# A change to a kernel

A Trainium2 kernel in Tile. Each change is traced through the code before it is run; then its result is given, and at the end why.

## The inputs

From the reference program:

~~~python
D_MODEL = 1024
BATCH = 1
SEQ = 1024
DEPTH = 1
CHUNK = 64
D_POOL = D_MODEL // 2
POOL_WINDOWS = (2, 4, 8, 16)
POOL_GROUPS = len(POOL_WINDOWS)
POOL_GC = D_POOL // POOL_GROUPS
D_MLSTM = D_MODEL // 2
N_HEADS = 4
HEAD_DIM = D_MLSTM // N_HEADS
CONV_K = 4
N_GROUPS = 4
EXPERTS_PER_GROUP = 8
N_EXPERTS = N_GROUPS * EXPERTS_PER_GROUP
TOP_K = 2
D_EXPERT = D_MODEL // 2
MOE_BLOCK = 128
EPS = 1e-6
SPLIT_SIZES = (D_POOL, D_MLSTM, D_MLSTM, D_MLSTM, D_MLSTM, N_HEADS, N_HEADS, D_MODEL, D_MODEL)
N_IN = sum(SPLIT_SIZES)
kernel_name = "hybrid_pool_mlstm_hmoe_block"
_drawn_inputs = setup_inputs
def setup_inputs(seed: int = 0) -> dict:
    key = jax.random.key(seed)
    ks = jax.random.split(key, 24)
    nrm = jax.random.normal
    f32 = jnp.float32
    x = nrm(ks[0], (BATCH, SEQ, D_MODEL), f32)
    g_mix = 1.0 + 0.1 * nrm(ks[1], (DEPTH, D_MODEL), f32)
    w_in = nrm(ks[2], (DEPTH, D_MODEL, N_IN), f32) * D_MODEL ** -0.5
    b_i = 0.1 * nrm(ks[3], (DEPTH, N_HEADS), f32)
    b_f = jnp.linspace(3.0, 6.0, N_HEADS, dtype=f32)[None] + 0.1 * nrm(ks[4], (DEPTH, N_HEADS), f32)
    b_if = jnp.concatenate([b_i, b_f], axis=-1)
    conv_q = nrm(ks[5], (DEPTH, CONV_K, D_MLSTM), f32) * CONV_K ** -0.5
    conv_k = nrm(ks[6], (DEPTH, CONV_K, D_MLSTM), f32) * CONV_K ** -0.5
    g_head = 1.0 + 0.1 * nrm(ks[7], (DEPTH, D_MLSTM), f32)
    w_pool = nrm(ks[8], (DEPTH, POOL_GROUPS, POOL_GC, POOL_GC), f32) * POOL_GC ** -0.5
    pool_scale = 1.0 + 0.1 * nrm(ks[9], (DEPTH, D_POOL), f32)
    w_br_a = nrm(ks[10], (DEPTH, D_POOL, D_MODEL), f32) * D_POOL ** -0.5
    w_br_b = nrm(ks[11], (DEPTH, D_MLSTM, D_MODEL), f32) * D_MLSTM ** -0.5
    w_out = nrm(ks[12], (DEPTH, D_MODEL, D_MODEL), f32) * D_MODEL ** -0.5
    g_ffn = 1.0 + 0.1 * nrm(ks[13], (DEPTH, D_MODEL), f32)
    w_rg = nrm(ks[14], (DEPTH, D_MODEL, N_GROUPS), f32) * D_MODEL ** -0.5
    b_rg = 0.01 * nrm(ks[15], (DEPTH, N_GROUPS), f32)
    w_re = nrm(ks[16], (DEPTH, D_MODEL, N_EXPERTS), f32) * D_MODEL ** -0.5
    b_re = 0.01 * nrm(ks[17], (DEPTH, N_EXPERTS), f32)
    w_e_gate = nrm(ks[18], (DEPTH, N_EXPERTS, D_MODEL, D_EXPERT), f32) * D_MODEL ** -0.5
    w_e_up = nrm(ks[19], (DEPTH, N_EXPERTS, D_MODEL, D_EXPERT), f32) * D_MODEL ** -0.5
    w_e_down = nrm(ks[20], (DEPTH, N_EXPERTS, D_EXPERT, D_MODEL), f32) * D_EXPERT ** -0.5
    g_final = 1.0 + 0.1 * nrm(ks[21], (D_MODEL,), f32)
    return {"x": x, "g_mix": g_mix, "w_in": w_in, "b_if": b_if, "conv_q": conv_q,
            "conv_k": conv_k, "g_head": g_head, "w_pool": w_pool, "pool_scale": pool_scale,
            "w_br_a": w_br_a, "w_br_b": w_br_b, "w_out": w_out, "g_ffn": g_ffn,
            "w_rg": w_rg, "b_rg": b_rg, "w_re": w_re, "b_re": b_re, "w_e_gate": w_e_gate,
            "w_e_up": w_e_up, "w_e_down": w_e_down, "g_final": g_final}
def setup_inputs(seed=0):
    import zlib
    import numpy as np
    out = dict(_drawn_inputs(seed))
    spreads = {}
    factors = {'b_rg': 42.114, 'b_re': 6.237}
    for name, (base, spread) in spreads.items():
        noise = np.random.default_rng([zlib.crc32(name.encode()), seed]).standard_normal(out[name].shape)
        drawn = base * np.exp(spread * noise) if base else spread * noise
        out[name] = __import__('jax').numpy.asarray(drawn.astype(out[name].dtype))
    for name, factor in factors.items():
        out[name] = (out[name] * factor).astype(out[name].dtype)
    return out
~~~

## The kernel

This version passes the check below. Parts that the changes do not touch are left out, as marked.

~~~python
from collections import deque
from contextlib import ExitStack
import concourse.bass as bass
import concourse.tile as tile
from concourse import mybir
from concourse.bass import ds
from concourse.masks import make_identity
from concourse._compat import with_exitstack
F32 = mybir.dt.float32
F32R = mybir.dt.float32r
BF = mybir.dt.bfloat16
I32 = mybir.dt.int32
U32 = mybir.dt.uint32
AF = mybir.ActivationFunctionType
OP = mybir.AluOpType
AX = mybir.AxisListType
P = 128
S = 1024
D = 1024
KT = D // P
TT = S // P
HS = 512
TH = HS // P
# ... lines 24 to 26 left out
NE = 32
NG = 4
EG = 8
FE = 512
# ... lines 31 to 33 left out
C_U, C_Q, C_K, C_V, C_O, C_I, C_F, C_GA, C_GB = 0, 512, 1024, 1536, 2048, 2560, 2564, 2568, 3592
# ... lines 35 to 39 left out
):
    nc = tc.nc
    PSUM = bass.MemoryType.PSUM
    xf = x.rearrange("b s d -> (b s) d")
    of = out.rearrange("b s d -> (b s) d")
# ... lines 45 to 47 left out
    cp = ctx.enter_context(tc.tile_pool(name="cp", bufs=1))
    dram = ctx.enter_context(tc.tile_pool(name="dram", bufs=1, space=bass.MemoryType.DRAM))
    xtd = dram.tile([S, D], F32, name="xtd")
    x1d = dram.tile([HS, D], F32, name="x1d")
    yd = dram.tile([2 * S, D], F32, name="yd")
    def bcast(row, n):
        return bass.AP(tensor=row.tensor, offset=row.offset, ap=[[0, P], [1, n]])
    identf = cp.tile([P, P], F32, name="identf")
# ... lines 56 to 59 left out
    gates = cp.tile([P, TT, 2], F32, name="gates")
# ... lines 61 to 65 left out
    cd = dn.enter_context(tc.tile_pool(name="cd", bufs=1))
    sm = dn.enter_context(tc.tile_pool(name="sm", bufs=2))
    wp = dn.enter_context(tc.tile_pool(name="wp", bufs=2))
    bxs = ctx.enter_context(ExitStack())
    rp = ctx.enter_context(tc.tile_pool(name="rp", bufs=2, side="right"))
# ... lines 71 to 74 left out
    ph = phs.enter_context(tc.tile_pool(name="ph", bufs=1, side="right"))
    pp = dn.enter_context(tc.tile_pool(name="pp", bufs=1, space=PSUM))
    st = {"tk": 0, "every": 4}
    def blk(shape, dt, name):
        return b8.tile(shape, dt, name=name, tag="b8")
    def bl2(shape, dt, name):
        return rp.tile(shape, dt, name=name, tag="b2")
    def blx(shape, dt, name):
        return bx.tile(shape, dt, name=name, tag="bx")
    def t2(shape, dt, name):
        return pt.tile(shape, dt, name=name, tag="t2", bufs=6)
    def t4(t, shape, name, pool=rp, tag="t4"):
        if t % 2 == 0:
            st[tag + name] = pool.tile([P, 2] + shape[1:], F32, name=f"{name}{t}", tag=tag)
        return st[tag + name][:, t % 2]
    def acc(shape, name):
        return pp.tile(shape, F32, name=name, tag="acc", bufs=4)
    def mps(shape, name):
        return pp.tile(shape, F32, name=name, tag="mps", bufs=4)
# ... lines 94 to 96 left out
    raw0 = [wp.tile([P, 4, 256], F32, name=f"raw0{kh}", tag="raw", bufs=3) for kh in range(2)]
# ... lines 98 to 164 left out
    enc = cd.tile([P, TT, 2, 3, NE], BF, name="enc")
# ... lines 166 to 171 left out
    def m2(shape, name):
        return ph.tile(shape, F32, name=name, tag="m2", bufs=5)
    def rsqrt(out_ap, v, shape, pool_name, fast=False, explog=False):
# ... lines 175 to 191 left out
    def split(hi, lo, src, eng=nc.vector):
        nc.scalar.activation(hi, src, AF.Copy)
        eng.tensor_tensor(lo, src, hi.bitcast(F32), op=OP.subtract)
    def wpiece(src, shape, name, raw=None, eng=nc.vector):
        if raw is None:
            raw = wp.tile([P] + shape, F32, name=name + "r", tag="raw", bufs=3)
# ... lines 198 to 210 left out
    queue = deque()
# ... lines 212 to 224 left out
    man.enter_context(tc.manual_schedule(engines={mybir.EngineType.PE}))
    def p0(hf, t):
# ... lines 227 to 238 left out
            xt = wp.tile([P, D], F32, name=f"x{g}", tag="raw", bufs=3)
            nc.sync.dma_start(xt, xf[g * P:(g + 1) * P])
        xn = t4(t, [P, D], f"xn{hf}")
        ss = sm.tile([P, 1], F32, name=f"ss{g}", tag="ss")
        nc.scalar.activation(xn, xt, AF.Square, accum_out=ss)
        rs = sm.tile([P, 1], F32, name=f"rs{g}", tag="rs")
# ... lines 245 to 263 left out
    def p0t(hf, t):
        g = hf * TH + t
        xn = st["xn", t]
        for i in range(2):
            tp = mps([P, 4, P], f"htp{g}{i}")
            for k in range(4):
                kk = 4 * i + k
                nc.tensor.transpose(tp[:, k, :], xn[:, kk * P:(kk + 1) * P], identf)
            split(st["hh", hf][i][:, :, t * P:(t + 1) * P], st["hl", hf][i][:, :, t * P:(t + 1) * P], tp)
    def zT(hf, o, piece, mid=()):
        wh, wl = piece
        hh, hl = st["hh", hf], st["hl", hf]
# ... lines 276 to 281 left out
    def u_if(hf):
        raw = ph.tile([P, KT, 8], F32, name=f"ifr{hf}", tag="ifr", bufs=1)
# ... lines 284 to 301 left out
        nc.scalar.activation(e_s, e_s, AF.Exp, scale=-1.0)
# ... lines 303 to 372 left out
    def u_vo(hf, n, ch, lead=False):
# ... lines 374 to 380 left out
        hh, hl = st.get(("hh", hf)), st.get(("hl", hf))
        o = [acc([P, 2, 256], f"vo{hf}{n}{ch}{i}") for i in range(2)]
        def part(kh, t, piece):
            wh, wl = piece
# ... lines 385 to 390 left out
        if lead:
            pcs = []
            for t in range(TH):
# ... lines 394 to 398 left out
                if t == 0:
                    hh, hl = st["hh", hf], st["hl", hf]
# ... lines 401 to 407 left out
        else:
            for kh in range(2):
                piece = wpiece(vo_src(n, ch, kh), [4, 256], f"wv{hf}{n}{ch}{kh}")
# ... lines 411 to 501 left out
        sb = ph.tile([P, H, 6], F32, name=f"st{g}", tag="st", bufs=2)
# ... lines 503 to 535 left out
    def u_u(hf, g):
# ... lines 537 to 546 left out
        for lv in range(g + 1):
            sh = 1 << lv
# ... lines 549 to 561 left out
    def u_po(hf, g):
# ... lines 563 to 567 left out
        nc.scalar.activation(plh[:, g, :], po, AF.Copy, scale=psc)
        nc.vector.scalar_tensor_tensor(pll[:, g, :], po, psc, plh[:, g, :].bitcast(F32), op0=OP.mult, op1=OP.subtract)
    def branch(o, piece, j, sh, sl):
        wh, wl = piece
        for k in (3, 2, 1, 0):
            mm3(o, wh[:, k, j * P:(j + 1) * P], wl[:, k, j * P:(j + 1) * P], sh[:, k, :], sl[:, k, :], k == 3, k == 0)
# ... lines 574 to 576 left out
    def u_ga(hf, c):
# ... lines 578 to 580 left out
        zp = wcol(w_in, C_GA + c * P, KT, f"wga{hf}{c}")
        if c % 2 == 0:
            st["bp"] = brpiece(w_br_a, c // 2, f"wa{hf}{c}")
        zT(hf, o, zp, [(1, (u_po, hf, 1)), (6, (u_po, hf, 0))] if c == 0 else ())
        th = t2([P, HS], F32, f"tga{hf}{c}")
        nc.scalar.activation(th, o, AF.Tanh, scale=0.5)
        yo = acc([P, HS], f"ya{hf}{c}")
        branch(yo, st["bp"], c % 2, st["plh"], st["pll"])
        nc.vector.scalar_tensor_tensor(st["ma", c // 4][:, c % 4, :], th, 1.0, yo, op0=OP.add, op1=OP.mult)
    def u_gb(hf, c):
# ... lines 591 to 593 left out
        o = acc([P, HS], f"gb{hf}{c}")
        zp = wcol(w_in, C_GB + c * P, KT, f"wgb{hf}{c}")
        if c % 2 == 0:
            st["bp"] = brpiece(w_br_b, c // 2, f"wb{hf}{c}")
        zT(hf, o, zp)
        th = t2([P, HS], F32, f"tgb{hf}{c}")
        nc.scalar.activation(th, o, AF.Tanh, scale=0.5)
        if c == 0:
            flush()
        yo = acc([P, HS], f"yb{hf}{c}")
        branch(yo, st["bp"], c % 2, st["hmh"], st["hml"])
        mt = t2([P, HS], F32, f"mt{hf}{c}")
# ... lines 606 to 613 stand in the diff
        if hf == 0:
            nc.sync.dma_start(wr[:, :, 0:NG], w_rg[0].rearrange("(k p) c -> p k c", p=P))
            nc.sync.dma_start(wr[:, :, NG:], w_re[0].rearrange("(k p) c -> p k c", p=P))
            nc.sync.dma_start(brb[:, 0:NG], bcast(b_rg[0], NG))
# ... lines 618 to 625 stand in the diff
        st["x1p", hf] = x1p
        st["x1", hf] = [x1p[t // 2][:, t % 2, :] for t in range(TH)]
        for t in range(TH):
            g = hf * TH + t
            nc.sync.dma_start(st["x1", hf][t], xf[g * P:(g + 1) * P])
        st["ssq"] = sm.tile([P, TH, 2], F32, name=f"ssq{hf}", tag="ssq", bufs=1)
    def finish(hf, t, ch, o):
        g = hf * TH + t
        x1 = st["x1", hf][t]
        xs = x1[:, ch * 512:(ch + 1) * 512]
        nc.vector.scalar_tensor_tensor(xs, o, 0.5, xs, op0=OP.mult, op1=OP.add)
        sq = sm.tile([P, 512], BF, name=f"fsq{g}{ch}", tag="fsq", bufs=1)
        nc.scalar.activation(sq, xs, AF.Square, accum_out=st["ssq"][:, t, ch:ch + 1])
        if ch == 1 and hf == 0:
            nc.sync.dma_start(x1d[g * P:(g + 1) * P], x1)
    def rt_tr(hf, t, k2):
        g = hf * TH + t
        if k2 == 0:
            if not hf:
                st["xT", t] = t4(t, [P, KT, P], f"xqT{hf}")
            elif t == 1:
                st["xT", t] = wp.tile([P, KT, P], F32, name=f"xqT{g}", tag="raw", bufs=3)
            else:
                st["xT", t] = cd.tile([P, KT, P], F32, name=f"xqT{g}", tag="gb", bufs=2)
        tp = mps([P, 4, P], f"xtp{g}{k2}")
# ... lines 651 to 661 stand in the diff
    def wo_piece(hf, ch, kk, n=0):
        return wpiece(wo_src(ch, kk), [2, 512], f"wo{hf}{ch}{kk}{n}")
    def wo_mm(hf, ch, kk, piece, t, first, last):
        if first:
            st["oo", t] = acc([P, 512], f"wo{hf}{ch}{t}")
        wh, wl = piece
        ts = slice(t * P, (t + 1) * P)
        for k in range(2):
            k8 = 2 * kk + k
            mm3(st["oo", t], st["mgh", k8 // 4][:, k8 % 4, ts], st["mgl", k8 // 4][:, k8 % 4, ts],
                wh[:, k, :], wl[:, k, :], first and k == 0, last and k == 1)
# ... lines 673 to 676 left out
    def b3(ap, shape):
        return ap.to_broadcast(shape)
    def drain(*gens):
        gens = list(gens)
        while gens:
            for g in list(gens):
                if next(g, g) is g:
                    gens.remove(g)
    def rt_rs(gr):
        hf, t0, n = gr
        ssq = st["ssq"]
        rv = sm.tile([P, n], F32, name=f"frv{hf}{t0}", tag=f"frv{hf * t0}", bufs=1)
        nc.vector.tensor_tensor(rv, ssq[:, t0:t0 + n, 0], ssq[:, t0:t0 + n, 1], op=OP.add)
        nc.vector.tensor_scalar(rv, rv, 1.0 / D, EPS, op0=OP.mult, op1=OP.add)
        rs = sm.tile([P, n], F32, name=f"frs{hf}{t0}", tag=f"frs{hf * t0}", bufs=1)
        rsqrt(rs, rv, [P, n], f"fn{hf}{t0}", explog=False)
        for t in range(n):
            st["rs", t0 + t] = rs[:, t:t + 1]
    def rt_rs1(t):
# ... lines 696 to 698 left out
        st["rs", t] = y
        nc.vector.tensor_scalar(v, ssq[:, t, 1:2], st["ssq0"], 1.0 / D, op0=OP.add, op1=OP.mult)
        nc.vector.tensor_scalar(vh, ssq[:, t, 1:2], st["ssq0"], -0.5 / D, op0=OP.add, op1=OP.mult)
# ... lines 702 to 710 left out
    def half_tile(gr, shape, dt, name):
        hf, t0, n = gr
# ... lines 713 to 715 left out
    def rt_top(gr):
        hf, t0, n = gr
        hg = slice(hf * TH + t0, hf * TH + t0 + n)
# ... lines 719 to 723 left out
            nc.vector.scalar_tensor_tensor(lg[:, t, 4:], lp[:, t, :], st["rs", t0 + t], brb, op0=OP.mult, op1=OP.add)
# ... lines 725 to 744 left out
        yield
        e8 = half_tile(gr, [8], F32, "e8")
        ei = half_tile(gr, [8], U32, "ei")
        for t in range(n):
            nc.vector.max(e8[:, t, :], el[:, t, :])
        yield
        for t in range(n):
            nc.vector.max_index(ei[:, t, :], e8[:, t, :], el[:, t, :])
        yield
        ef = half_tile(gr, [2], F32, "ef")
        nc.vector.tensor_copy(ef, ei[:, :, 0:2])
        yield
        nc.vector.tensor_tensor(eids[:, hg, 0:1], ef[:, :, 0:1], ef[:, :, 1:2], op=OP.min)
        nc.vector.tensor_tensor(eids[:, hg, 1:2], ef[:, :, 0:1], ef[:, :, 1:2], op=OP.max)
        yield
        eh = half_tile(gr, [2, NE], BF, "eh")
        nc.vector.tensor_tensor(eh, b3(iotaf[:, None, None, 0:NE], [P, n, 2, NE]), b3(eids[:, hg, :, None], [P, n, 2, NE]),
                                op=OP.is_equal)
        yield
        both = half_tile(gr, [NE], BF, "both")
        nc.vector.tensor_tensor(both, eh[:, :, 0, :], eh[:, :, 1, :], op=OP.add)
        st["rt", t0] = (lg, g8, e8, ef, eh, both)
    def rt_rank_mm(gr):
        hf, t0, n = gr
        both = st["rt", t0][5]
        rp = mps([P, n, NE], f"rp{hf}{t0}")
# ... lines 771 to 775 left out
        st["rp", t0] = rp
    def rt_enc(gr, act=False):
        hf, t0, n = gr
        hg = slice(hf * TH + t0, hf * TH + t0 + n)
        eh, both = st["rt", t0][4:]
        if act:
            nc.scalar.activation(enc[:, hg, :, 0, :], eh, AF.Copy, scale=pcol)
            nc.scalar.activation(enc[:, hg, :, 2, :], eh, AF.Copy, scale=float((hf * TH + t0 + 1) * P))
            nc.scalar.activation(enc[:, hg, 1, 1, :], eh[:, :, 1, :], AF.Copy)
            return
        nc.vector.tensor_scalar(enc[:, hg, :, 0, :], eh, pcol, None, op0=OP.mult)
        nc.vector.tensor_tensor(enc[:, hg, :, 2, :], eh, b3(tp1[:, hg, None, None], [P, n, 2, NE]), op=OP.mult)
        nc.vector.tensor_copy(enc[:, hg, 1, 1, :], eh[:, :, 1, :])
    def rt_prev(gr):
        hf, t0, n = gr
        for t in range(n):
            nc.vector.tensor_tensor(prevsum, prevsum, st["rt", t0][5][:, t, :], op=OP.add)
            yield
    def rt_rank(gr):
        hf, t0, n = gr
        hg = slice(hf * TH + t0, hf * TH + t0 + n)
        eh = st["rt", t0][4]
        rj = half_tile(gr, [2, NE], F32, "rj")
        nc.vector.tensor_tensor(rj, eh, b3(st["rp", t0][:, :, None, :], [P, n, 2, NE]), op=OP.mult)
        yield
        nc.vector.reduce_sum(ranks[:, hg, :], rj, axis=AX.X)
# ... lines 802 to 825 stand in the diff
        ng = sm.tile([P, TH, 4], F32, name=f"ng{hf}", tag="ng", bufs=1)
        ge = sm.tile([P, TH, NG], F32, name=f"ge{hf}", tag="ge", bufs=1)
        q = [ng[:, :, i:i + 1] for i in range(4)]
        eng = nc.gpsimd if hf else nc.vector
# ... lines 830 to 843 left out
        eng.tensor_tensor(gates[:, hg, 0:1], q[0], q[1], op=OP.add)
        eng.tensor_tensor(gates[:, hg, 1:2], q[2], gates[:, hg, 0:1], op=OP.subtract)
    RING = (("t4", 2, 0), ("b2", 1, 0), ("r0", 3, 1), ("b2", 1, 0), ("r1", 6, 1), ("b8", 4, 2))
    ring = [(tag, pool) for tag, n, pool in RING for _ in range(n)]
    RA = len(ring)
    raws = {}
    EORD = [g * EG + i for i in range(EG) for g in range(NG)]
    order = []
# ... lines 852 to 856 left out
    where = {ec: n for n, ec in enumerate(order)}
    def rawslot(n, shape, name):
        tag, pool = ring[n % RA]
        pool = rp if pool == 0 else b8 if pool == 2 else r0 if tag == "r0" else r1
        return pool.tile(shape, F32, name=name, tag=tag, bufs=2 if pool is rp else dict((a, b) for a, b, _ in RING)[tag])
    def load(n, q=nc.sync):
        p_, c = order[n]
        e = EORD[p_]
        if c < 4:
            w = w_gate if c < 2 else w_up
            srcap = w[e, (c % 2) * 512:(c % 2) * 512 + 512, :].rearrange("(p k) f -> p k f", k=4)
            raws[n] = raws.get(n) or rawslot(n, [P, 4, FE], f"rw{n}")
        else:
            srcap = w_down[e, (c - 4) * 256:(c - 4) * 256 + 256, :].rearrange("(p k) f -> p k f", k=2)
            raws[n] = raws.get(n) or rawslot(n, [P, 4, FE], f"rw{n}")
        dst_ = raws[n] if c < 4 else raws[n].rearrange("p a b -> p (a b)").rearrange("p (a b) -> p a b", a=2)
        q.dma_start(dst_, srcap)
    def run(*calls):
        for c in calls:
            c[0](*c[1:])
    for hf in range(2):
# ... lines 878 to 892 left out
        else:
            drain(chain)
        if hf:
            gr = (0, 0, TH)
# ... lines 897 to 899 left out
            def rank0():
                rt_rank_mm(gr)
                rt_enc(gr)
                drain(rt_rank(gr))
                drain(rt_prev(gr))
            bg((rt_rs, gr), (lambda: drain(rt_top(gr)),), (rt_xq, gr, 0), (rt_xq, gr, 1), (rt_xq, gr, 2), (rank0,), (rt_xq, gr, 3),
# ... lines 906 to 926 left out
        bg((ml_c, hf, 2), (ml_h, hf, 3), (run,), (run,), (ml_c, hf, 3))
        run(*[(u_u, hf, g) for g in (3, 2, 1, 0)])
        for c in range(KT):
            u_ga(hf, c)
        for c in range(KT):
            u_gb(hf, c)
            if hf:
                if c == 0:
                    phs.close()
                    r0 = ctx.enter_context(tc.tile_pool(name="r0", bufs=1, side="right", reuse_waits="tile"))
                    load(0)
                    load(1)
                elif c <= 3:
                    load(c + 2)
                elif c == 5:
                    load(2)
        if hf:
            bxs.close()
            r1 = ctx.enter_context(tc.tile_pool(name="r1", bufs=1, side="right", reuse_waits="tile"))
        p4_start(hf)
        for ch in range(2):
            pcs = []
            for kk in range(4):
                pcs.append(wo_piece(hf, ch, kk))
                for t in range(TH - hf * ch):
                    wo_mm(hf, ch, kk, pcs[kk], t, kk == 0, kk == 3)
                if hf == 0 and kk % 2 == 0:
                    p0(1, 2 * ch + kk // 2)
                    p0t(1, 2 * ch + kk // 2)
                if hf and 4 * ch + kk < 7:
                    load(6 + 4 * ch + kk, nc.scalar)
    ga_, gc_, gb_ = (1, 0, 2), (1, 2, 1), (1, 3, 1)
    t = TH - 1
    wo_mm(1, 1, 2, pcs[2], t, True, False)
    wo_mm(1, 1, 3, pcs[3], t, False, False)
    rt_rs((1, 0, 3))
    pcs[0] = wo_piece(1, 1, 0, 1)
# ... lines 964 to 969 stand in the diff
    vman = ExitStack()
    vman.enter_context(tc.manual_schedule(engines={mybir.EngineType.DVE, mybir.EngineType.SP}))
# ... lines 972 to 993 stand in the diff
    def after():
# ... lines 995 to 1001 stand in the diff
        nc.vector.scalar_tensor_tensor(src, idp[:, 0, :], -float(P), f, op0=OP.add, op1=OP.add)
        nc.vector.scalar_tensor_tensor(dst, idp[:, 1, :], float(S), src, op0=OP.mult, op1=OP.add)
    rt_rank_mm(gb_)
    rt_enc(gb_, True)
    rt_gate(1)
    drain(rt_rank(gb_))
    cnp = mps([P, NE], "cnp")
    idp = mps([P, 2, NE], "idp")
    for n in range(2 * TT):
        e_ = enc[:, n // 2, n % 2]
# ... lines 1012 to 1016 left out
    decode(idp, NE, src, dst, sm.tile([P, NE], F32, name="idf", tag="idf", bufs=1))
# ... lines 1018 to 1020 left out
    nc.vector.tensor_scalar(nbi, cnp, float(P - 1), None, op0=OP.add)
# ... lines 1022 to 1029 left out
    mq = mo.enter_context(tc.tile_pool(name="mq", bufs=1, space=PSUM, reuse_waits="tile"))
    early = {}
    def mt(shape, dt, name, tag, bufs):
        if early.get(tag):
# ... lines 1034 to 1040 stand in the diff
        if tag == "xy":
            xy = ts
        elif tag in ("wlo", "whi"):
            early[tag] = ts
        else:
            ov[tag] = ts[0]
    xgs = {}
    nxy = [0]
# ... lines 1049 to 1064 stand in the diff
            xh, xl = st["x", 0]
# ... lines 1066 to 1081 stand in the diff
        n = where[ec]
        if ld and j == 0 and n + RA < 6 * NE:
            load(n + RA)
        hi = mt([P, 2, FE], F32R, f"wh{n}{j}", "whi", 3)
        lo = mt([P, 2, FE], F32R, f"wl{n}{j}", "wlo", 3)
        split(hi, lo, raws[n][:, 2 * j:2 * j + 2, :])
        return hi, lo
    def mm6(os, ah, al, piece, first, last):
        wh, wl = piece
        for i in range(2):
            nc.tensor.matmul(os[i], ah[i], wh[:, i, :], start=first[i], stop=False)
            nc.tensor.matmul(os[i], al[i], wh[:, i, :], start=False, stop=False)
        for i in range(2):
            nc.tensor.matmul(os[i], ah[i], wl[:, i, :], start=False, stop=last[i])
    def gate_up(e, n, mid=None):
        xh, xl = st["x", e]
        o = mq.tile([P, FE], F32, name=f"gu{e}{n}", tag="gu", bufs=4)
        for c in range(2):
            for j in range(2):
                kk = 4 * c + 2 * j
                mm6([o, o], [xh[:, kk + i, :] for i in range(2)], [xl[:, kk + i, :] for i in range(2)],
                    piece((e, 2 * n + c), j), (kk == 0, False), (False, kk == KT - 2))
            if mid and c == 0:
# ... lines 1105 to 1119 stand in the diff
        st["h", e] = (hh, hl)
    scat = []
    def down(e):
        hh, hl = st["h", e]
        yo = mq.tile([P, 2, FE], F32, name=f"y{e}", tag="yo", bufs=1)
# ... lines 1125 to 1136 stand in the diff
    def scatter(e, ys):
        sc = nc.gpsimd.indirect_dma_start(out=yd, out_offset=bass.IndirectOffsetOnAxis(ap=dst[:, EORD[e]:EORD[e] + 1], axis=0),
                                          in_=ys, in_offset=None, bounds_check=2 * S - 1, oob_is_err=False)
        for o_ in scat:
# ... lines 1141 to 1144 left out
    spm.enter_context(tc.manual_schedule(engines={mybir.EngineType.SP, mybir.EngineType.Pool}))
    gather(0)
# ... lines 1147 to 1149 left out
    for n in range(2):
        pre[((0, 0), n)] = piece((0, 0), n, False)
    man.close()
    with tc.For_i(0, nov, 1) as it:
        z = ov["hl"].rearrange("p a b -> p (a b)")
# ... lines 1155 to 1161 left out
        nc.vector.tensor_scalar(oe_i, ebs[0:1, 0:1], float(NE - 1), None, op0=OP.min)
# ... lines 1163 to 1165 left out
        nc.vector.tensor_scalar(ebs[:, 1:2], ebs[:, 1:2], 1.0, float(P), op0=OP.add, op1=OP.mult)
        nc.vector.tensor_scalar(em, eids, ebs[:, 0:1], None, op0=OP.is_equal)
        nc.vector.tensor_scalar(rk, ranks, ebs[:, 1:2], None, op0=OP.subtract)
        oidp = mq.tile([P, KT, P], F32, name="oidp", tag="tr", bufs=1)[:, 0, 0:2].rearrange("p (a e) -> p a e", e=1)
        for n in range(2 * TT):
# ... lines 1171 to 1175 left out
            nc.vector.tensor_scalar(en[:, 1:2], emn, float(n % 2), None, op0=OP.mult)
            nc.vector.tensor_scalar(en[:, 2:3], emn, float((n // 2 + 1) * P), None, op0=OP.mult)
# ... lines 1178 to 1180 left out
        xg = xy[2]
        nc.vector.memset(xg, 0.0)
        nc.gpsimd.indirect_dma_start(out=xg, out_offset=None, in_=xtd,
                                     in_offset=bass.IndirectOffsetOnAxis(ap=osrc[:, 0:1], axis=0),
                                     bounds_check=S - 1, oob_is_err=False)
        xT = ov["xh"]
        tp = mq.tile([P, KT, P], F32, name="otp", tag="tr", bufs=1)
        for k in range(KT):
            nc.tensor.transpose(tp[:, k, :], xg[:, k * P:(k + 1) * P], identf)
        nc.vector.tensor_copy(xT, tp)
        er = nc.sync.value_load(oe_i[0:1, 0:1], min_val=0, max_val=NE - 1)
        wts = [ov["xl"], xy[3].rearrange("p (k f) -> p k f", k=2)]
        ps = []
        nw = 0
        for n, w in ((0, w_gate), (1, w_up)):
            o = mq.tile([P, FE], F32, name=f"ogu{n}", tag="gu", bufs=4)
            for c in range(2):
                for half in range(2):
                    wt = wts[nw % len(wts)]
                    nw += 1
                    nc.sync.dma_start(wt, w[ds(er, 1), c * 512:(c + 1) * 512, :].rearrange(
                        "o (p k) f -> p (o k) f", k=4)[:, 2 * half:2 * half + 2, :])
                    for k in range(2):
                        kk = 4 * c + 2 * half + k
# ... lines 1205 to 1215 stand in the diff
        yo = [yo[:, n, :] for n in range(2)]
        for c in range(2):
            for k in range(2):
                wt = wts[nw % len(wts)]
# ... lines 1220 to 1222 left out
                for n in range(2):
                    nc.tensor.matmul(yo[n], hT[:, 2 * c + k, :], wt[:, n, :], start=c == 0 and k == 0,
                                     stop=c == 1 and k == 1)
        ys = xy[0]
        for n in range(2):
            nc.vector.tensor_copy(ys[:, n * 512:(n + 1) * 512], yo[n])
        nc.gpsimd.indirect_dma_start(out=yd, out_offset=bass.IndirectOffsetOnAxis(ap=odst[:, 0:1], axis=0),
# ... lines 1230 to 1240 stand in the diff
        t, a = g // 2, g % 2
        nc.vector.scalar_tensor_tensor(zs[t][:, a, :], zs[t][:, a, :], gates[:, g, 0:1], x1s[t][:, a, :],
                                       op0=OP.mult, op1=OP.add)
    lo_reads, low = [], [4, 5, 6, 7]
    for e in range(NE + 1):
        if e < NE:
            og = gate_up(e, 0, (htrans, e - 1) if e else None)
            glu(e, og, gate_up(e, 1, None if e else (xtrans, 1)))
            if e + 2 < NE:
                gather(e + 2)
# ... lines 1251 to 1258 left out
        if e == NE - NG + 1:
            zs = [rawslot(6 * NE + t, [P, 2, D], f"z{t}") for t in range(TH)]
            for t in (2, 3):
                y_lo(t)
            x1s = [rawslot(6 * NE + 4 + t, [P, 2, D], f"x1r{t}") for t in range(2)] + st["x1p", 1]
            for t in range(2):
                y_lo(t)
# ... lines 1266 to 1289 stand in the diff
    def zy(g):
        return zs[g // 2][:, g % 2, :], yhi[g // 2][:, g % 2, :]
    def fin_m(g):
# ... lines 1293 to 1299 stand in the diff
        nc.scalar.activation(vh[:, gs], ss[:, gs], AF.Copy, scale=-0.5 / D, bias=-0.5 * EPS)
    def fin_r(t):
        gs = slice(2 * t, 2 * t + 2)
        r, n, v = rs[:, gs], na[:, gs], vh[:, gs]
# ... lines 1304 to 1307 left out
    def fin_o(g):
        z, y = zy(g)
        nc.vector.scalar_tensor_tensor(y, zp.get(g, z), rs[:, g:g + 1], gfb, op0=OP.mult, op1=OP.mult)
    def fin_d(t, a):
        g = 2 * t + a
        nc.sync.dma_start(of[g * P:(g + 1) * P], yhi[t][:, a, :])
    fs = ctx.enter_context(ExitStack())
# ... lines 1315 to 1336 stand in the diff
            fin_d(t, a)
_INS = ['x', 'g_mix', 'w_in', 'b_if', 'conv_q', 'conv_k', 'g_head', 'w_pool', 'pool_scale', 'w_br_a', 'w_br_b',
        'w_out', 'g_ffn', 'w_rg', 'b_rg', 'w_re', 'b_re', 'w_e_gate', 'w_e_up', 'w_e_down', 'g_final']
_OUTS = [((1, 1024, 1024), 'float32')]
def kernel(**inputs):
    import numpy as _np
    import concourse.bacc as _bacc
    import concourse.tile as _tile
    from concourse import mybir as _mybir
    from concourse.bass_utils import run_bass_kernel_spmd as _run
# ... lines 1347 to 1353 stand in the diff
        dt = _mybir.dt.from_np(_np.dtype(dtype))
        args.append(nc.dram_tensor(f"out_{i}_dram", shape, dt, kind="ExternalOutput").ap())
    with _tile.TileContext(nc) as tc:
        kernel_body(tc, *args)
    r = _run(nc, [arrays], core_ids=[0])
    return r.results[0]["out_0_dram"]
~~~

## The check

Each version is built for the chip and then run in the instruction-level simulator with its race detector on. The run must end, and the outputs must be finite and agree with the reference within bounds. A version can fail by a data race, a semaphore race, a deadlock, NaN or inf, wrong values, a read of memory that it has not written, or a refusal by the build. The simulator fills memory that was never written with NaN and refuses most reads of bytes that still belong to an earlier tile. Tile gives a tile its slot at its first write; tiles of one tag take their slots in the order in which the code first writes them, while other ready work may be reordered; a deadlock over slots is found when the kernel is built.

## Change 1, to the kernel above

~~~diff
--- before.py
+++ after.py
@@ -606,8 +606,6 @@
         nc.vector.scalar_tensor_tensor(mt, th, 1.0, yo, op0=OP.add, op1=OP.mult)
         nc.vector.tensor_tensor(mt, mt, st["ma", c // 4][:, c % 4, :], op=OP.add)
         split(st["mgh", c // 4][:, c % 4, :], st["mgl", c // 4][:, c % 4, :], mt)
-    def perm(ap):
-        return ap.rearrange("p (c q k) -> p c k q", c=2, k=4)
     def p4_start(hf):
         st["gffn"] = cd.tile([P, D], F32, name=f"gffnb{hf}", tag="gb", bufs=2)
         nc.sync.dma_start(st["gffn"], bcast(g_ffn[0], D))
@@ -618,8 +616,6 @@
             nc.sync.dma_start(brb[:, NG:], bcast(b_re[0], NE))
             nc.vector.tensor_tensor(wr, wr, chn[:, 36:44][:, :, None].to_broadcast([P, KT, NG + NE]), op=OP.mult)
         if hf:
-            st["gffnp"] = cd.tile([P, D], F32, name="gffnp", tag="gb", bufs=2)
-            nc.gpsimd.tensor_copy(st["gffnp"].rearrange("p (c k q) -> p c k q", c=2, k=4), perm(st["gffn"]))
             x1p = [r1.tile([P, 2, D], F32, name=f"x1{hf}{i}") for i in range(2)]
         else:
             x1p = [bl2([P, 2, D], F32, f"x1{hf}{i}") for i in range(2)]
@@ -651,11 +647,11 @@
         for k in range(4):
             nc.tensor.transpose(tp[:, k, :], st["x1", hf][t][:, (4 * k2 + k) * P:(4 * k2 + k + 1) * P], identf)
         nc.scalar.activation(st["xT", t][:, 4 * k2:4 * k2 + 4, :], tp, AF.Copy)
-    def rt_lg(gr, t):
+    def rt_lg(gr, t, part=None):
         hf, t0, n = gr
-        if t == t0:
+        if t == t0 and part != 1:
             st["lp", t0] = pp.tile([P, n, NG + NE], F32, name=f"lp{hf}{t0}", tag="acc", bufs=4)
-        for k in range(KT):
+        for k in range(4 * (part or 0), 4 if part == 0 else KT):
             nc.tensor.matmul(st["lp", t0][:, t - t0, :], st["xT", t][:, k, :], wr[:, k, :], start=k == 0, stop=k == KT - 1)
     def wo_src(ch, kk):
         return w_out[kk * 256:(kk + 1) * 256, ch * 512:(ch + 1) * 512].rearrange("(k p) c -> p k c", p=P)
@@ -802,24 +798,12 @@
         yield
         nc.vector.tensor_tensor(ohr[:, hg], b3(iotaf[:, None, None, :], [P, n, 2, P]), b3(ranks[:, hg, :, None], [P, n, 2, P]),
                                 op=OP.is_equal)
-    def rt_xq(gr, t, pool=()):
+    def rt_xq(gr, t):
         hf = gr[0]
         g = hf * TH + t
-        xq = wp.tile([P, 2, 4, P], F32, name=f"xq{g}", tag="raw", bufs=3) if hf else t4(t, [P, 2, 4, P], f"xq{hf}")
-        x1 = st["x1", hf][t]
-        if len(pool) == 2:
-            nc.scalar.activation(xq, perm(x1), AF.Copy, scale=st["rs", t])
-            nc.gpsimd.tensor_tensor(xq, xq, st["gffnp"].rearrange("p (c k q) -> p c k q", c=2, k=4), op=OP.mult)
-        else:
-            for c in range(2):
-                if c in pool:
-                    nc.scalar.activation(xq[:, c], perm(x1)[:, c], AF.Copy, scale=st["rs", t])
-                    nc.gpsimd.tensor_tensor(xq[:, c], xq[:, c], st["gffnp"].rearrange("p (c k q) -> p c k q", c=2, k=4)[:, c],
-                                            op=OP.mult)
-                else:
-                    gp = st["gffnp"].rearrange("p (c k q) -> p c k q", c=2, k=4) if hf else perm(st["gffn"])
-                    nc.vector.scalar_tensor_tensor(xq[:, c], perm(x1)[:, c], st["rs", t], gp[:, c], op0=OP.mult, op1=OP.mult)
-        nc.sync.dma_start(xtd[g * P:(g + 1) * P], xq.rearrange("p c k q -> p (c k q)"))
+        xq = wp.tile([P, D], F32, name=f"xq{g}", tag="raw", bufs=3) if hf else t4(t, [P, D], f"xq{hf}")
+        nc.vector.scalar_tensor_tensor(xq, st["x1", hf][t], st["rs", t], st["gffn"], op0=OP.mult, op1=OP.mult)
+        nc.sync.dma_start(xtd[g * P:(g + 1) * P], xq)
     def rt_gate(hf):
         hg = slice(hf * TH, (hf + 1) * TH)
         lg, g8, e8, ef = st["lg"], st["g8"], st["e8"], st["ef"]
@@ -964,6 +948,9 @@
     pcs[1] = wo_piece(1, 1, 1, 1)
     load(13)
     load(14)
+    raws[RA - 1] = rawslot(RA - 1, [P, 4, FE], "x0")
+    x0 = raws[RA - 1].rearrange("p a b -> p (a b)")[:, 0:D]
+    nc.gpsimd.memset(x0, 0.0)
     st["f1"] = sm.tile([P, 6], F32, name="f1", tag="f1", bufs=1)
     st["ssq0"] = st["f1"][:, 0:1]
     nc.vector.tensor_scalar(st["ssq0"], st["ssq"][:, t, 0:1], D * EPS, None, op0=OP.add)
@@ -972,22 +959,25 @@
     run((rt_tr, 1, 0, 0), (rt_tr, 1, 0, 1), (rt_tr, 1, 1, 0), (rt_tr, 1, 1, 1), (rt_lg, ga_, 0))
     st["every"], st["tk"] = 1, 0
     bg((run, (rt_lg, ga_, 1), (rt_tr, 1, 2, 0)), (rt_tr, 1, 2, 1))
+    rt_xq(ga_, 0)
+    load(15)
+    rt_xq(ga_, 1)
     wo_mm(1, 1, 0, pcs[0], t, False, False)
-    rt_xq(ga_, 0, (0, 1))
-    load(15)
-    rt_xq(ga_, 1, (0, 1))
-    rt_xq(gc_, 2, (0, 1))
-    drain(rt_top(ga_))
+    top_a = rt_top(ga_)
+    for _ in range(6):
+        next(top_a)
+    rt_tr(1, t, 0)
     wo_mm(1, 1, 1, pcs[1], t, False, True)
+    drain(top_a)
     rt_lg(gc_, 2)
     rt_rank_mm(ga_)
-    run((rt_tr, 1, t, 0), (rt_tr, 1, t, 1), (rt_lg, gb_, t))
-    rt_enc(ga_)
+    rt_lg(gb_, t, 0)
+    rt_tr(1, t, 1)
+    rt_lg(gb_, t, 1)
+    rt_xq(gc_, 2)
+    rt_enc(ga_, True)
     def rs_xq():
         yield from rt_rs1(t)
-        yield
-        rt_xq(gb_, t, (1,))
-        load(16)
     drain(rs_xq(), rt_top(gc_), rt_prev(ga_))
     rt_rank_mm(gc_)
     rt_enc(gc_, True)
@@ -995,7 +985,10 @@
         yield from rt_prev(gc_)
         yield from rt_rank(ga_)
         yield from rt_rank(gc_)
-    drain(rt_top(gb_), after())
+    top_b = rt_top(gb_)
+    next(top_b)
+    rt_xq(gb_, t)
+    drain(top_b, after())
     both = st["rt", t][5]
     def decode(idp, n, src, dst, f):
         nc.vector.tensor_scalar(f, idp[:, 0, :], 0.0, BIG, op0=OP.is_equal, op1=OP.mult)
@@ -1034,7 +1027,7 @@
             return early[tag].pop(0)
         return mp.tile(shape, dt, name=name, tag=tag, bufs=bufs)
     ov = {}
-    for tag, shape, dt, bufs in (("xy", [D], F32, 4), ("xl", [2, FE], F32, 1), ("xh", [KT, P], F32, 1), ("hp", [2, 2, P], F32, 1),
+    for tag, shape, dt, bufs in (("xy", [D], F32, 4), ("xl", [2, FE], F32, 1), ("xh", [KT, P], F32, 1), ("hp", [FE], F32, 1),
                                  ("hh", [4, P], F32, 1), ("hl", [4, P], F32, 1), ("whi", [2, FE], F32R, 3),
                                  ("wlo", [2, FE], F32R, 3)):
         ts = [mp.tile([P] + shape, dt, name=f"{tag}_{n}", tag=tag, bufs=bufs) for n in range(bufs)]
@@ -1049,16 +1042,15 @@
     def next_xy():
         nxy[0] += 1
         return xy[nxy[0] % 4]
-    nc.gpsimd.memset(xy[1], 0.0)
     def gather(e):
-        xgs[e] = next_xy()
+        xgs[e] = next_xy() if e else x0
         nc.gpsimd.indirect_dma_start(out=xgs[e], out_offset=None, in_=xtd,
                                      in_offset=bass.IndirectOffsetOnAxis(ap=src[:, EORD[e]:EORD[e] + 1], axis=0),
                                      bounds_check=S - 1, oob_is_err=False)
     def xsplit(e, k2):
         xh, xl = st["x", e]
         ks = slice(4 * k2, 4 * k2 + 4)
-        split(xh[:, ks, :], xl[:, ks, :], st["xtp", e][:, ks, :])
+        split(xh[:, ks, :], xl[:, ks, :], st["xtp", e][k2])
     def xtrans(e):
         xg = xgs[e]
         if e == 1:
@@ -1066,16 +1058,21 @@
         else:
             xh = mt([P, KT, P], F32R, f"xh{e}", "xh", 1)
             xl = mt([P, KT, P], F32R, f"xl{e}", "xl", 1)
-        tp = mq.tile([P, KT, P], F32, name=f"tp{e}", tag="tr", bufs=1)
-        st["x", e], st["xtp", e] = (xh, xl), tp
+        st["x", e] = (xh, xl)
+        if e < 2:
+            tp = [mq.tile([P, KT, P], F32, name=f"tp{e}{k2}", tag="yo" if k2 else "tr", bufs=1)[:, 0:4, :] for k2 in range(2)]
+        else:
+            t8 = mq.tile([P, KT, P], F32, name=f"tp{e}", tag="tr", bufs=1)
+            tp = [t8[:, 0:4, :], t8[:, 4:8, :]]
+        st["xtp", e] = tp
         for k in range(KT):
-            nc.tensor.transpose(tp[:, k, :], xg[:, k * P:(k + 1) * P], identf)
+            nc.tensor.transpose(tp[k // 4][:, k % 4, :], xg[:, k * P:(k + 1) * P], identf)
             if e < 2 and k == 3:
                 xsplit(e, 0)
         if e == 0:
             xsplit(e, 1)
         elif e > 1:
-            split(xh, xl, tp)
+            split(xh, xl, t8)
     def piece(ec, j, ld=True):
         if (ec, j) in pre:
             return pre.pop((ec, j))
@@ -1105,15 +1102,15 @@
                 mid[0](*mid[1:])
         return o
     def glu(e, og, ou):
-        hp = mt([P, 2, 2, P], F32, f"hp{e}", "hp", 1)
-        nc.scalar.activation(hp, og.rearrange("p (c q k) -> p c k q", c=2, k=2), AF.Silu)
-        nc.vector.tensor_tensor(hp, hp, ou.rearrange("p (c q k) -> p c k q", c=2, k=2), op=OP.mult)
+        hp = mt([P, FE], F32, f"hp{e}", "hp", 1)
+        nc.scalar.activation(hp, og, AF.Silu)
+        nc.vector.tensor_tensor(hp, hp, ou, op=OP.mult)
         st["hp", e] = hp
     def htrans(e):
         hp = st["hp", e]
         tp = mq.tile([P, KT, P], F32, name=f"th{e}", tag="tr", bufs=1)[:, 0:4, :]
         for k in range(4):
-            nc.tensor.transpose(tp[:, k, :], hp[:, k // 2, k % 2, :], identf)
+            nc.tensor.transpose(tp[:, k, :], hp[:, k * P:(k + 1) * P], identf)
         hh = mt([P, 4, P], F32R, f"hh{e}", "hh", 1)
         hl = mt([P, 4, P], F32R, f"hl{e}", "hl", 1)
         split(hh, hl, tp)
@@ -1125,12 +1122,20 @@
         for c in range(2):
             for k in range(2):
                 kk = 2 * c + k
+                if e == NE - 1 and kk == 3:
+                    wh, wl = piece((e, 4 + c), k)
+                    for n in range(2):
+                        nc.tensor.matmul(yo[:, n, :], hh[:, kk, :], wh[:, n, :], start=False, stop=False)
+                        nc.tensor.matmul(yo[:, n, :], hl[:, kk, :], wh[:, n, :], start=False, stop=False)
+                        nc.tensor.matmul(yo[:, n, :], hh[:, kk, :], wl[:, n, :], start=False, stop=True)
+                    continue
                 mm6([yo[:, n, :] for n in range(2)], [hh[:, kk, :]] * 2, [hl[:, kk, :]] * 2,
                     piece((e, 4 + c), k), (kk == 0, kk == 0), (kk == 3, kk == 3))
         ys = next_xy()
         if e == NE - 1:
             nc.scalar.activation(ys[:, 0:FE], yo[:, 0, :], AF.Copy)
-            nc.vector.tensor_copy(ys[:, FE:], yo[:, 1, :])
+            nc.vector.tensor_copy(ys[:, FE:FE + 256], yo[:, 1, 0:256])
+            nc.scalar.activation(ys[:, FE + 256:], yo[:, 1, 256:], AF.Copy)
         else:
             nc.scalar.activation(ys, yo.rearrange("p n f -> p (n f)"), AF.Copy)
         return ys
@@ -1205,11 +1210,11 @@
                         nc.tensor.matmul(o, xT[:, kk, :], wt[:, k, :], start=kk == 0, stop=kk == KT - 1)
             ps.append(o)
         hp = ov["hp"]
-        nc.scalar.activation(hp, ps[0].rearrange("p (c q k) -> p c k q", c=2, k=2), AF.Silu)
-        nc.vector.tensor_tensor(hp, hp, ps[1].rearrange("p (c q k) -> p c k q", c=2, k=2), op=OP.mult)
+        nc.scalar.activation(hp, ps[0], AF.Silu)
+        nc.vector.tensor_tensor(hp, hp, ps[1], op=OP.mult)
         tp = mq.tile([P, KT, P], F32, name="otp", tag="tr", bufs=1)[:, 0:4, :]
         for k in range(4):
-            nc.tensor.transpose(tp[:, k, :], hp[:, k // 2, k % 2, :], identf)
+            nc.tensor.transpose(tp[:, k, :], hp[:, k * P:(k + 1) * P], identf)
         hT = ov["hh"]
         nc.vector.tensor_copy(hT, tp)
         yo = mq.tile([P, 2, FE], F32, name="oy", tag="yo", bufs=1)
@@ -1230,11 +1235,13 @@
                                      in_=ys, in_offset=None, bounds_check=2 * S - 1, oob_is_err=False)
     man = ctx.enter_context(ExitStack())
     man.enter_context(tc.manual_schedule(engines={mybir.EngineType.PE}))
+    nc.gpsimd.memset(xy[1], 0.0)
+    gather(1)
     for n in (2, 3, 0):
         nc.gpsimd.memset(xy[n], 0.0)
-    gather(1)
     load(RA)
     xtrans(0)
+    load(RA - 1)
     def y_lo(t):
         lo_reads.append(nc.sync.dma_start(zs[t], yd[2 * t * P:(2 * t + 2) * P].rearrange("(a p) d -> p a d", p=P)))
     def z_lo(g):
@@ -1266,24 +1273,20 @@
                 nc.sync.dma_start(x1s[t], x1d[2 * t * P:(2 * t + 2) * P].rearrange("(a p) d -> p a d", p=P))
             spare = rawslot(6 * NE + 6, [P, 2, D], "spare")
             gfb = rawslot(6 * NE + 7, [P, D], "gfb")
-            nc.sync.dma_start(spare[0:1, 0, :], g_final.rearrange("(o d) -> o d", o=1))
+            nc.sync.dma_start(gfb, bcast(g_final, D))
             yhi = [rawslot(6 * NE + 8 + t, [P, 2, D], f"yh{t}") for t in range(TH)]
         if e:
             ys = down(e - 1)
             sc = scatter(e - 1, ys)
             for r_ in lo_reads:
                 tc.declare_no_dep(sc.ins, r_.ins, reason="the last expert of a group is no token's lower one")
-    for n in range(2):
-        gp = mq.tile([P, 512], F32, name=f"gfp{n}", tag="gu", bufs=4)
-        nc.tensor.matmul(gp, identf[0:1, 0:1].to_broadcast([1, P]), spare[0:1, 0, n * 512:(n + 1) * 512], start=True, stop=True)
-        nc.scalar.activation(gfb[:, n * 512:(n + 1) * 512], gp, AF.Copy)
     man.close()
     sm = ctx.enter_context(tc.tile_pool(name="smf", bufs=1))
     fin = sm.tile([P, 4 * TT + 2], F32, name="fin")
     ss, rs, na, vh = [fin[:, i * TT:(i + 1) * TT] for i in range(4)]
     epsf, warm = fin[:, 4 * TT:4 * TT + 1], fin[:, 4 * TT + 1:4 * TT + 2]
     nc.gpsimd.memset(epsf, EPS)
-    nc.scalar.activation(warm, gfb[:, D - 1:D], AF.Square)
+    nc.scalar.activation(warm, epsf, AF.Square)
     nc.scalar.activation(warm, warm, AF.Sqrt)
     def y_hi(g):
         nc.sync.dma_start(yhi[g // 2][:, g % 2, :], yd[S + g * P:S + (g + 1) * P])
@@ -1293,7 +1296,7 @@
         z, y = zy(g)
         nc.vector.scalar_tensor_tensor(z, y, gates[:, g, 1:2], z, op0=OP.mult, op1=OP.add)
     def fin_q(g):
-        nc.scalar.activation(x1s[0][:, g % 2, :], zp.get(g, zy(g)[0]), AF.Square, accum_out=ss[:, g:g + 1])
+        nc.scalar.activation(spare[:, g % 2, :], zp.get(g, zy(g)[0]), AF.Square, accum_out=ss[:, g:g + 1])
     def fin_s(t):
         gs = slice(2 * t, 2 * t + 2)
         nc.scalar.activation(rs[:, gs], ss[:, gs], AF.Sqrt, scale=1.0 / D, bias=epsf)
@@ -1315,22 +1318,25 @@
     fs.enter_context(tc.manual_schedule(engines={mybir.EngineType.DVE, mybir.EngineType.Activation, mybir.EngineType.Pool}))
     for g in range(TT):
         y_hi(g)
-    onpe = {2: "yo", 5: "tr"}
-    dg = mt([P, 2, 2, P], F32, "dg", "hp", 1)
+    onpe = {1: "tr", 3: "yo", 5: "tr", 7: "yo"}
+    dg = mt([P, 4, P], F32, "dg", "hp", 1)
     for i, g in enumerate(onpe):
-        nc.scalar.activation(dg[:, i, 0, :], identf, AF.Copy, scale=gates[:, g, 1:2])
+        nc.scalar.activation(dg[:, i, :], identf, AF.Copy, scale=gates[:, g, 1:2])
     for g in low + [0, 1, 2, 3]:
         z_lo(g)
     zp = {}
-    for i, (g, tag) in enumerate(onpe.items()):
-        z = mq.tile([P, 2, FE], F32, name=f"zp{g}", tag=tag, bufs=1)
+    def fin_p(g):
+        i = list(onpe).index(g)
+        z = mq.tile([P, 2, FE], F32, name=f"zp{g}", tag=onpe[g], bufs=1)
         for n in range(2):
             nc.tensor.matmul(z[:, n, :], identf, zy(g)[0][:, n * FE:(n + 1) * FE], start=True, stop=False)
         for n in range(2):
-            nc.tensor.matmul(z[:, n, :], dg[:, i, 0, :], zy(g)[1][:, n * FE:(n + 1) * FE], start=False, stop=True)
+            nc.tensor.matmul(z[:, n, :], dg[:, i, :], zy(g)[1][:, n * FE:(n + 1) * FE], start=False, stop=True)
         zp[g] = z.rearrange("p n f -> p (n f)")
-    steps = dict(m=fin_m, q=fin_q, s=fin_s, r=fin_r, o=fin_o)
-    for w_ in 'm0 q0 m1 q1 s0 q2 m3 q3 r0 o0 s1 o1 m4 q4 r1 o2 o3 q5 s2 m6 q6 m7 r2 q7 o4 s3 o5 r3 o6 o7'.split():
+    fin_p(1)
+    fin_p(3)
+    steps = dict(m=fin_m, p=fin_p, q=fin_q, s=fin_s, r=fin_r, o=fin_o)
+    for w_ in 'm0 q0 q1 s0 m2 q2 r0 o0 q3 s1 o1 p5 m4 q4 r1 o2 o3 p7 q5 s2 m6 q6 r2 o4 q7 s3 o5 r3 o6 o7'.split():
         steps[w_[0]](int(w_[1]))
     for t in range(TH):
         for a in range(2):
@@ -1347,7 +1353,12 @@
     nc = _bacc.Bacc("TRN2", target_bir_lowering=False, num_devices=1)
     arrays, args = {}, []
     for name in _INS:
-        a = _np.ascontiguousarray(inputs[name])
+        a = _np.asarray(inputs[name])
+        if name in ('w_e_gate', 'w_e_up', 'w_e_down'):
+            k = 2 if name == 'w_e_down' else 4
+            sh = a.shape
+            a = a.reshape(sh[1], sh[2] // (k * P), k, P, sh[3]).transpose(0, 1, 3, 2, 4).reshape(sh)
+        a = _np.ascontiguousarray(a)
         arrays[f"in_{name}_dram"] = a
         args.append(nc.dram_tensor(f"in_{name}_dram", a.shape, _mybir.dt.from_np(a.dtype), kind="ExternalInput").ap())
     for i, (shape, dtype) in enumerate(_OUTS):
~~~

### Trace

1. The diff, in order:
- `perm` and `gffnp` (tag `gb`) go.
- `rt_lg` gains `part`.
- `rt_xq` becomes one DVE op on [P, D].
- `x0` is a new view of `raws[16]` (tag `b8`), memset on Pool.
- The tail of phase 4 is reordered: `top_a` is stepped six times, `rt_tr(1, t, 0)` moves up, `rt_enc(ga_)` becomes `rt_enc(ga_, True)`, `load(16)` leaves, and `top_b` is split.
- `hp` becomes [P, FE].
- `gather(0)` uses `x0`, and the memset of `xy[1]` moves behind the loop.
- `xtrans` uses tags `tr` and `yo` for e < 2.
- The last `down` reorders matmuls and splits its copy.
- `load(RA - 1)` is added, and `gfb` comes by DMA.
- `fin_q` writes `spare`; `fin_p` and `onpe` take four tiles.
- The host permutes the expert weights.

2. Host permutation. For gate and up, `reshape(32, 2, 4, 128, 512).transpose(0, 1, 3, 2, 4)` puts original row c*512 + k*128 + p at c*512 + p*4 + k. `load` reads `"(p k) f -> p k f", k=4`, so `raws[n][p, k]` is original row (4c+k)*128 + p. That matches an unpermuted `xg[:, k * P:(k + 1) * P]`. For down, k=2 gives rows (2c+k)*128 + p against `hp[:, k * P:(k + 1) * P]`. The overflow loop reads with kk = 4c + 2·half + k, the same map. The layouts agree.

3. `rt_lg` parts. Part 0 runs k 0..3 with start at k=0, and part 1 runs k 4..7 with stop at 7 and no new tile. `rt_tr(1, t, 1)` between them writes an `mps` tile, another bank, so the open group's written-bits survive.

4. Tag `gb` (2 slots). `gffnb1` now lives until the last `rt_xq`; xqT4, xqT6 and xqT7 share the other slot. Could xqT7 block? Its first write is the ACT copy in `rt_tr(1, t, 0)`, waiting for `rt_lg(gc_, 2)`. PE reaches that after `wo_mm(1, 1, 1, ...)`, which needs neither that copy nor its tile. The first PE reader of xqT7 is `rt_lg(gb_, t, 0)`, later. There is no cycle in the printed lines; when the background queue pops is left out.

5. Tag `b8`. RA = 2+1+3+1+6+4 = 17, so entries 13..16 are `b8`. First writes go 13, 14, 16 (`x0`), 15. The `mgh`/`mgl` parts for k8 < 4 are read last by `wo_mm` kk=1, which depends on no SP transfer behind `load(15)`. xq5's DMA waits behind `load(15)`, and nothing before that `wo_mm` needs it. `load(16)` later finds `raws.get(16)` and overwrites `x0` behind the transposes of `xtrans(0)`, a tracked hazard on one tile.

6. `next(top_a)` six times. The printed part of `rt_top` has six yields: before `e8`, after `max`, after `max_index`, after `ef`, after `eids`, after `eh`. Hidden ones can only add, so no StopIteration arises. `drain(top_a)` precedes `rt_rank_mm(ga_)`, which reads `st["rt", 0]`.

7. `rt_enc(ga_, True)`. `ga_ = (1, 0, 2)`, so hf=1, t0=0, n=2 and `hg` is slice(4, 6). Does the act branch equal the vector branch? The vector branch writes `enc[:, hg, :, 2, :]` as `eh` times `tp1[:, hg, ...]`, a factor per tile. The act branch uses `scale=float((hf * TH + t0 + 1) * P)`, one immediate: (4+0+1)*128 = 640 for both tiles. The overflow loop prints the intended factor, `float((n // 2 + 1) * P)`: 640 for tile 4 and 768 for tile 5. Until now the act form served only `gc_` and `gb_`, both with n=1. Tile 5 is therefore encoded as tile 4.

8. Following that value: `decode` subtracts P, so a token at partition p of tile 5 decodes to 512 + p instead of 640 + p. `src` stays in bounds, so the gather fetches tile 4's row from `xtd`. `dst` is `S * idp[:, 1, :] + src`, so `scatter` writes row 512 + p or 1536 + p. In the main path no `dst` falls in 640..767 or 1664..1791. Each token of tile 5 loses both rows.

9. Who else writes those `yd` rows? `yd = dram.tile([2 * S, D], ...)` has no fill in the printed lines; the writers are the main scatter and the overflow scatter. Overflow covers only ranks past 128 of an expert, and cannot fill the whole tile. `y_lo(2)` loads `yd[512:768]`, rows 640..767 included, and `y_hi(5)` loads `yd[1664:1792]`. Unwritten bytes are NaN. `z_lo(5)` multiplies by a gate and adds, then `fin_p(5)` multiplies identity and `dg` with these rows. A hidden fill of `yd` would leave finite wrong rows instead.

10. `xtrans`: PSUM is `gu` 4 + `tr` 2 + `yo` 2 = 8 banks. For e=1 the `yo` tile is needed by `down(0)` only after x1 has been split. `gather(1)` takes `xy[1]`, memset just before; the rotation is the old one shifted, `down(0)` taking `xy[0]`.

11. Last `down`: DVE reads `yo[:, 1, 0:256]` while ACT reads `yo[:, 1, 256:]`, one bank. The Trainium skill's page on PSUM says two engines reading one bank × quadrant collide. Tile orders same-bank pairs of two engines within a tensor, which closes it. The kk=3 matmuls give all three products and stop once per bank.

12. Finish. r1 first writes: two `zs`, two `x1s`, `gfb`, `spare` = 6 for 6 slots. `p5` (tag `tr`) follows `o1`, `p7` (tag `yo`) follows `o3`; q5 and q7 come after their p. `warm` reads `epsf`, which was memset. `dg` is [P, 4, P] for four entries, 2 KiB as before.

13. Weighing: steps 7 and 8 are certain on every schedule, since `scale` is a build-time constant; no race or deadlock was found ahead of them. The forecast is NaN through the `yd` rows of tile 5 that no scatter writes. The alternatives are a report as an unwritten read, or wrong values if `yd` is filled in unseen lines.

Verdict before the run: it produces NaN or inf (chance of passing: 4 in 100).

### Result

The version failed with a data race.

~~~text
RaceCondition: Single-core race (core 0)
WRITE(yd_62) without proper synchronization with prior op WRITE(yd_62) that updates DMASW7_49 to 16, but this WRITE only waited on DMASW7_49 >= 0. Both are SDMA packets (numbered per (queue, engine) ring, over the whole run, in the order their producers registered them): prior is packet #5 on SWDGE queue 0 (qPoolDynamic) engine 11; current is packet #7 on SWDGE queue 0 (qPoolDynamic) engine 6: different SDMA engines of one queue, and nothing but a waited semaphore orders packets across engines. Remedy: wait the earlier DMA's semaphore before issuing the later one, or keep every packet of one d [cut]
Prior Instruction I-6772 :  PL DMACopy wait:S[Activation_49]>=393 out=[dt.float32@yd_62_set:[[1024, 2048], [1, 1024]]] in=[dt.float32@xy_0_6243_set:[[1024, 128], [1, 1024]], dt.int32@dst_70_set:[[32, 128], [1, 1]], R[Pool_val_2047_6770]] queue=qPoolDynamic mode=Copy oob_is_err=False cce_op=AluOpType.bypass single_packet=False ant_dge_precooked=False  update:S[DMASW7_49]+=16
Current Instruction I-6939 :  PL DMACopy wait:S[Activation_49]>=409 out=[dt.float32@yd_62_set:[[1024, 2048], [1, 1024]]] in=[dt.float32@xy_2_6245_set:[[1024, 128], [1, 1024]], dt.int32@dst_70_set+8:[[32, 128], [1, 1]], R[Pool_val_2047_6937]] queue=qPoolDynamic mode=Copy oob_is_err=False cce_op=AluOpType.bypass single_packet=False ant_dge_precooked=False  update:S[DMASW1_49]+=16
~~~

## Trying a fix

Step 7's encoding fault, step 8's displaced rows: tile 5 tokens share tile 4's `yd` rows, so I-6772 (expert 0, column 0) and I-6939 (expert 1, column 8) can write one row. I-6939 waits only for DMASW7_49 >= 0, not 16. The message is cut.

~~~diff
--- before.py
+++ after.py
@@ -777,5 +777,7 @@
         if act:
             nc.scalar.activation(enc[:, hg, :, 0, :], eh, AF.Copy, scale=pcol)
-            nc.scalar.activation(enc[:, hg, :, 2, :], eh, AF.Copy, scale=float((hf * TH + t0 + 1) * P))
+            for i in range(n):
+                g = hf * TH + t0 + i
+                nc.scalar.activation(enc[:, g, :, 2, :], eh[:, i], AF.Copy, scale=float((g + 1) * P))
             nc.scalar.activation(enc[:, hg, 1, 1, :], eh[:, :, 1, :], AF.Copy)
             return
~~~

Tiles 4 and 5 now receive 640 and 768, both exact in BF, while encoding stays on ScalarE. Each token and choice again owns one row, so scatters no longer overlap and the rows of tile 5 are filled. One additional small activation uses no new tile. The main risk is a later fault in the finish, especially the `zp` tiles or `spare`, which the early stop hid; the printed slot orders there look sound. Chance of passing: 86 in 100.

The patched version passed the check.

The pass confirms that per-tile scales remove the race and that no later fault was hidden; it was not run on a chip. The patch cures the fault, keeps the encoding on ScalarE and adds one small activation for `ga_`. The try's "expert 1, column 8" is wrong: `EORD[1]` is 8, so column 8 is expert 8, second in loop order. No other printed place needs mending.

## Why change 1 failed

Scatters left unordered are sound only while they write distinct rows. Before the change `rt_enc(ga_)` took the vector branch, whose `tp1` factor is per tile, so every token and choice owned one row. A chip would be harmed: the DMA page of the Trainium skill says that nothing orders DMAs across the engines, and even in order no scatter of the main path would write tile 5's rows.

The trace in hindsight. Step 7 found the wrong constant and step 8 derived the row: "`scatter` writes row 512 + p or 1536 + p". The fault was located; the way it fails was not. Steps 8 and 9 asked only which rows lose their writer, never which rows gain a second one. Step 13 then said "no race or deadlock was found ahead of them", although no step had looked at the order between scatters.

Tile 4's correct tokens also decode to 512 + p, so duplicates follow from step 8's own arithmetic. The printed `scatter` walks its predecessors with `for o_ in scat:`, and the loop calls `tc.declare_no_dep(sc.ins, r_.ins, ...)` on the ground that rows do not meet. Both were signs that order here leans on distinct rows. The body of the `scat` loop is left out; that the later scatter does not wait for the earlier one is read from the message. The scatters of the first two experts in loop order also come long before `y_lo` or `fin_p` could read a missing row, so the race is met before the NaN of step 9, which no run reached. The patched version's pass bears out the tile scales of step 7.

To carry over. When a change corrupts the indices of an indirect scatter, list the rows written twice as well as the rows left unwritten, and check what orders the scatters that share a row. A branch with one immediate scale that so far served only groups of one tile needs a check when it is given a group of two.
